# A change to a kernel

A Trainium2 kernel in Tile. Each change is traced through the code before it is run; then its result is given, and at the end why.

## The inputs

From the reference program:

~~~python
D_MODEL = 1024
BATCH = 1
SEQ = 256
DEPTH = 2
HEAD_DIM = 64
NSA_HEADS = 8
NSA_KV_HEADS = 2
NSA_GROUP = NSA_HEADS // NSA_KV_HEADS
RET_HEADS = 8
CMP_BLOCK = 32
CMP_STRIDE = 16
CMP_HIDDEN = 256
SEL_BLOCK = 64
N_SELECT = 16
N_LOCAL_SEL = 2
WINDOW = 512
Q_BLOCK = 128
RET_CHUNK = 128
D_FF = 3584
N_EXPERTS = 8
TOP_K = 2
PLE_DIM = 256
EPS = 1e-6
NEG_INF = -1e30
BIG = 1e9
N_DENSE = (DEPTH + 1) // 2
N_MOE = DEPTH // 2
NSA_Q_COLS = NSA_HEADS * HEAD_DIM
NSA_KV_COLS = NSA_KV_HEADS * HEAD_DIM
NSA_GATE_COLS = 3 * NSA_HEADS
RET_COLS = RET_HEADS * HEAD_DIM
SPLIT_SIZES = (NSA_Q_COLS,) + (NSA_KV_COLS,) * 6 + (NSA_GATE_COLS,) + (RET_COLS,) * 4
IN_COLS = NSA_Q_COLS + 6 * NSA_KV_COLS + NSA_GATE_COLS + 4 * RET_COLS
MIX_WIDTH = NSA_Q_COLS + RET_COLS
kernel_name = "hybrid_nsa_retention_moe_ple"
_drawn_inputs = setup_inputs
def setup_inputs(seed: int = 0) -> dict:
    key = jax.random.key(seed)
    k = jax.random.split(key, 21)
    nrm = lambda kk, shape, scale: jax.random.normal(kk, shape, jnp.float32) * scale
    gain = lambda kk, shape: 1.0 + 0.01 * jax.random.normal(kk, shape, jnp.float32)
    return {
        "x": nrm(k[0], (BATCH, SEQ, D_MODEL), 1.0),
        "p": nrm(k[1], (DEPTH, BATCH, SEQ, PLE_DIM), 1.0),
        "w_in": nrm(k[2], (DEPTH, D_MODEL, IN_COLS), D_MODEL ** -0.5),
        "w_out": nrm(k[3], (DEPTH, MIX_WIDTH, D_MODEL), MIX_WIDTH ** -0.5),
        "g_mix": gain(k[4], (DEPTH, D_MODEL)),
        "g_ffn": gain(k[5], (DEPTH, D_MODEL)),
        "g_ple": gain(k[6], (DEPTH, D_MODEL)),
        "g_final": gain(k[7], (D_MODEL,)),
        "cmp_pos": nrm(k[8], (DEPTH, 2, CMP_BLOCK, HEAD_DIM), 0.1),
        "cmp_w1": nrm(k[9], (DEPTH, 2, CMP_BLOCK, HEAD_DIM, CMP_HIDDEN), (CMP_BLOCK * HEAD_DIM) ** -0.5),
        "cmp_w2": nrm(k[10], (DEPTH, 2, CMP_HIDDEN, HEAD_DIM), CMP_HIDDEN ** -0.5),
        "ret_gn": gain(k[11], (DEPTH, RET_COLS)),
        "ffn_gate": nrm(k[12], (N_DENSE, D_MODEL, D_FF), D_MODEL ** -0.5),
        "ffn_up": nrm(k[13], (N_DENSE, D_MODEL, D_FF), D_MODEL ** -0.5),
        "ffn_down": nrm(k[14], (N_DENSE, D_FF, D_MODEL), D_FF ** -0.5),
        "moe_router": nrm(k[15], (N_MOE, D_MODEL, N_EXPERTS), D_MODEL ** -0.5),
        "moe_gate": nrm(k[16], (N_MOE, N_EXPERTS, D_MODEL, D_FF), D_MODEL ** -0.5),
        "moe_up": nrm(k[17], (N_MOE, N_EXPERTS, D_MODEL, D_FF), D_MODEL ** -0.5),
        "moe_down": nrm(k[18], (N_MOE, N_EXPERTS, D_FF, D_MODEL), D_FF ** -0.5),
        "ple_proj": nrm(k[19], (DEPTH, PLE_DIM, D_MODEL), PLE_DIM ** -0.5),
        "ple_gate": nrm(k[20], (DEPTH, D_MODEL, D_MODEL), D_MODEL ** -0.5),
    }
def setup_inputs(seed=0):
    import zlib
    import numpy as np
    out = dict(_drawn_inputs(seed))
    spreads = {}
    factors = {'g_ple': 200.0, 'g_final': 188.901, 'ret_gn': 10.033, 'g_ffn': 5.103, 'cmp_pos': 3.239}
    for name, (base, spread) in spreads.items():
        noise = np.random.default_rng([zlib.crc32(name.encode()), seed]).standard_normal(out[name].shape)
        drawn = base * np.exp(spread * noise) if base else spread * noise
        out[name] = __import__('jax').numpy.asarray(drawn.astype(out[name].dtype))
    for name, factor in factors.items():
        out[name] = (out[name] * factor).astype(out[name].dtype)
    return out
~~~

## The kernel

This version passes the check below. Parts that the changes do not touch are left out, as marked.

~~~python
from contextlib import ExitStack
import numpy as np
import concourse.bass as bass
import concourse.tile as tile
from concourse import mybir
from concourse._compat import with_exitstack
F32 = mybir.dt.float32
F32R = mybir.dt.float32r
I32 = mybir.dt.int32
AF = mybir.ActivationFunctionType
ALU = mybir.AluOpType
AX = mybir.AxisListType
S, D, FF, NE, PLE = 256, 1024, 3584, 8, 256
DEPTH = 2
KC = D // 128
NT = S // 128
FCH = FF // 512
# ... lines 18 to 24 stand in the diff
    c = {}
    c["ident"] = np.eye(128, dtype=np.float32)
    p = np.arange(128)[:, None]
    k = np.arange(256)[None, :]
# ... lines 29 to 62 left out
    c["tri"] = (np.arange(128)[:, None] < np.arange(128)[None, :]).astype(np.float32)
    c["slots"] = np.broadcast_to(np.arange(128, dtype=np.float32)[None], (128, 128)).copy()
    e = np.arange(8)
    c["tie"] = np.broadcast_to((e[None, :] < e[:, None]).astype(np.float32).reshape(1, 64), (128, 64)).copy()
    names = ("ident", "qscale", "slopes", "cdist", "cmask", "comb", "vmask", "dist", "tri", "slots", "tie")
    small = {n: c.pop(n) for n in names}
    c["pack"] = np.concatenate([small[n] for n in names], axis=1)
    at, o = {}, 0
    for n in names:
        at[n] = (o, o + small[n].shape[1])
# ... lines 73 to 75 left out
def trunk(ctx: ExitStack, tc: tile.TileContext, a, cst, at, out, stop=None):
# ... lines 77 to 79 left out
    base = ctx.enter_context(tc.tile_pool(name="base", bufs=1))
    rawp = ctx.enter_context(tc.tile_pool(name="rawp", bufs=RAWS))
    hip = ctx.enter_context(tc.tile_pool(name="hip", bufs=PARTS))
    lop = ctx.enter_context(tc.tile_pool(name="lop", bufs=PARTS))
    nrm = ctx.enter_context(tc.tile_pool(name="nrm", bufs=1))
    small = ctx.enter_context(tc.tile_pool(name="small", bufs=2))
    psw = ctx.enter_context(tc.tile_pool(name="psw", bufs=4, space=bass.MemoryType.PSUM))
    psa = ctx.enter_context(tc.tile_pool(name="psa", bufs=4, space=bass.MemoryType.PSUM))
    def bank(n=512):
        w = psw.tile([128, 512], F32, name="w")
        return w
# ... lines 91 to 93 left out
    h = base.tile([128, NT, D], F32, name="h")
    pack = base.tile([128, cst["pack"].shape[1]], F32, name="pack")
    K = {n: pack[:, o0:o1] for n, (o0, o1) in at.items()}
    ident = K["ident"]
# ... lines 98 to 103 stand in the diff
        N.gains()
        for n in range(2):
            N.half(0, n)
    def rest_in(N):
        nc.sync.dma_start(h[:, 1], a["x"][0, 128:256, :])
        for n in range(2):
            N.half(1, n)
        nc.sync.dma_start(pack[:, 128:], cst["pack"][:, 128:])
        rows = nrm.tile([128, 128], F32, name="junk")
        nc.vector.memset(rows, 0.0)
        nc.scalar.dma_start(rows[0:8], a["ret_gn"].rearrange("i (c p) -> (i c) p", p=128))
        nc.scalar.dma_start(rows[8:72], a["cmp_pos"].rearrange("i k (j a) d -> (i k j) (a d)", a=2))
        return rows
    def transpose_rows(rows):
# ... lines 118 to 123 stand in the diff
        v = raw[:, :n].rearrange("p (a b) -> p a b", b=shape[1])
        nc.sync.dma_start(v, src)
        return raw, v
    def split(raw, shape, step=1):
        n = shape[0] * shape[1]
        hi = hip.tile([128, 2048], F32R, name="hi")
        lo = lop.tile([128, 2048], F32R, name="lo")
        for j in range(2 // step):
            c = slice(j * step * n // 2, (j + 1) * step * n // 2)
            nc.scalar.copy(hi[:, c], raw[:, c])
            nc.vector.tensor_tensor(lo[:, c], raw[:, c], hi[:, c].bitcast(F32), op=ALU.subtract)
        return tuple(x[:, :n].rearrange("p (a b) -> p a b", b=shape[1]) for x in (hi, lo))
    def weights(src, shape, pool=rawp, step=1):
        raw, _ = load(src, shape, pool)
        return split(raw, shape, step)
    def part(w, kk, cols=slice(None)):
        return pair(w, slice(None), kk, cols)
# ... lines 141 to 148 left out
    def pair(x, *ix):
        return x[0].__getitem__(ix), x[1].__getitem__(ix)
    def rsqrt(v, n):
# ... lines 152 to 155 left out
        nc.vector.tensor_scalar(x, v, EPS, None, op0=ALU.add)
        nc.vector.tensor_scalar(it, x.bitcast(I32), 1, None, op0=ALU.arith_shift_right)
        nc.vector.tensor_scalar(y.bitcast(I32), it, -1.0, float(0x5f3759df), op0=ALU.mult, op1=ALU.add)
        for _ in range(3):
            nc.vector.tensor_tensor(w, y, y, op=ALU.mult)
            nc.vector.scalar_tensor_tensor(w, w, -0.5, x, op0=ALU.mult, op1=ALU.mult)
            nc.vector.scalar_tensor_tensor(y, w, 1.5, y, op0=ALU.add, op1=ALU.mult)
        return y
    class Norm:
        def __init__(self, src):
            self.src = src
            self.g = nrm.tile([128, D], F32, name="gb")
            self.x = None
            self.ss = small.tile([128, NT, 2], F32, name="ss")
        def gains(self):
            nc.sync.dma_start(self.g, bass.AP(tensor=self.src.tensor, offset=self.src.offset, ap=[[0, 128], [1, D]]))
            return self
        def half(self, t, n):
            if self.x is None:
                self.x = nrm.tile([128, NT, D], F32, name="xn")
            ns = slice(n * 512, (n + 1) * 512)
            nc.vector.tensor_tensor(self.x[:, t, ns], h[:, t, ns], self.g[:, ns], op=ALU.mult)
            junk = nrm.tile([128, 512], F32, name="junk")
            nc.scalar.activation(junk, h[:, t, ns], AF.Square, scale=1.0 / 32.0, accum_out=self.ss[:, t, n:n + 1])
        def begin(self):
            self.hi = nrm.tile([128, KC, S], F32R, name="xhi")
            self.lo = nrm.tile([128, KC, S], F32R, name="xlo")
            return self.hi, self.lo
        def tile(self, t):
            q = slice(t * 128, (t + 1) * 128)
            for b in range(KC // 4):
                p = bank()
                for j in range(4):
                    k = 4 * b + j
                    nc.tensor.transpose(p[:, j * 128:(j + 1) * 128], self.x[:, t, k * 128:(k + 1) * 128], ident)
                pv = p.rearrange("p (k s) -> p k s", k=4)
                ks = slice(4 * b, 4 * b + 4)
                nc.scalar.copy(self.hi[:, ks, q], pv)
                nc.vector.tensor_tensor(self.lo[:, ks, q], pv, self.hi[:, ks, q].bitcast(F32), op=ALU.subtract)
        def factors(self, t, times=()):
            x, y, w, v = (small.tile([128, 1], F32, name="r1_" + c) for c in "xywv")
            it = small.tile([128, 1], I32, name="r1_i")
            ss = self.ss[:, t]
            nc.vector.scalar_tensor_tensor(x, ss[:, 0:1], EPS, ss[:, 1:2], op0=ALU.add, op1=ALU.add)
            nc.vector.tensor_scalar(it, x.bitcast(I32), 1, None, op0=ALU.arith_shift_right)
            nc.vector.tensor_scalar(y.bitcast(I32), it, -1.0, float(0x5f3759df), op0=ALU.mult, op1=ALU.add)
            nc.vector.scalar_tensor_tensor(w, y, y, x, op0=ALU.mult, op1=ALU.mult)
            nc.vector.scalar_tensor_tensor(y, w, -3.0, y, op0=ALU.add, op1=ALU.mult)
            nc.vector.scalar_tensor_tensor(w, y, y, x, op0=ALU.mult, op1=ALU.mult)
            nc.vector.scalar_tensor_tensor(v, w, -40.0 / 3.0, w, op0=ALU.add, op1=ALU.mult)
            nc.vector.scalar_tensor_tensor(y, v, 80.0, y, op0=ALU.add, op1=ALU.mult)
            r = small.tile([128, 1 + len(times)], F32, name=f"r{t}")
            for j, c in enumerate((1.0,) + tuple(times)):
                nc.vector.tensor_scalar(r[:, j:j + 1], y, c * -3.0 / 256.0, None, op0=ALU.mult)
            return [r[:, j:j + 1] for j in range(1 + len(times))]
    def along(rs):
        p = bank()
        for t in range(NT):
            d = small.tile([128, 128], F32, name="diag")
            nc.vector.tensor_scalar(d, ident, rs[t], None, op0=ALU.mult)
            nc.tensor.matmul(p[:, t * 128:(t + 1) * 128], ones, d, start=True, stop=True)
        R = nrm.tile([128, S], F32, name="R")
        nc.vector.tensor_copy(R, p[:, 0:S])
        return R
    def to_pair(pool, src, shape, name, bufs=None):
        hi = pool.tile(shape, F32R, name=name + "h", bufs=bufs)
        lo = pool.tile(shape, F32R, name=name + "l", bufs=bufs)
        nc.scalar.copy(hi, src)
        nc.vector.tensor_tensor(lo, src, hi.bitcast(F32), op=ALU.subtract)
        return hi, lo
# ... lines 226 to 232 left out
        held = []
# ... lines 234 to 253 left out
    def residual(N, rs=None):
        def finish(t, n, p):
            hs = h[:, t, n * 512:(n + 1) * 512]
# ... lines 257 to 262 left out
    def mixer(i, pool, N, after, between, then):
        x = N.begin()
        N.tile(0)
# ... lines 266 to 285 left out
        for t in range(NT):
            o = bank()
            proj(w, [(o, slice(0, 512), t, True)])
            if t == 0:
                between()
                N.tile(1)
# ... lines 292 to 332 left out
        for kv in range(2):
# ... lines 334 to 344 left out
            nc.scalar.copy(b, pu[:, 0:256])
            us.append(b)
        w = cols(1536, 280)
        pv = [acc(), acc()]
        jobs = [(pv[t][:, 0:280], slice(0, 280), t, True) for t in range(NT)]
        proj(w, jobs, (0,))
        pt = bank()
        for kv in range(2):
            for c in range(2):
                o = (kv * 2 + c) * 32
                nc.tensor.matmul(pt[:, o:o + 32], us[kv][:, c * 128:(c + 1) * 128], K["comb"], start=True, stop=True)
# ... lines 356 to 360 left out
        for t in range(NT):
            nc.vector.tensor_scalar(vsw[:, t].rearrange("p b c -> p (b c)"), pv[t][:, 0:256], rs[t], None, op0=ALU.mult)
            nc.scalar.activation(gates[:, t], pv[t][:, 256:280], AF.Exp, scale=f[t][1])
        nc.vector.tensor_scalar(gates, gates, 1.0, None, op0=ALU.add)
        nc.vector.reciprocal(gates, gates)
        gv = gates.rearrange("p t (b g r) -> p t b r g", b=3, g=2)
        pc = bank()
# ... lines 368 to 377 left out
        pvr = bank()
        hr = pool.tile([128, 2, 4, 32], F32, name="hr")
        nc.vector.tensor_copy(hr, hid[:, 1, :, None, :].to_broadcast([128, 2, 4, 32]))
        for c in range(2):
            nc.tensor.matmul(pvr[:, 0:64], hr[:, c].rearrange("p r n -> p (r n)"), w2[:, 1, c, :],
                             start=(c == 0), stop=(c == 1))
# ... lines 384 to 390 stand in the diff
                nc.tensor.matmul(ps[:, t * 128 + c * 32:t * 128 + c * 32 + 32], qT[:, c, t * 128:(t + 1) * 128],
                                 kcz, start=True, stop=True)
        lc = pool.tile([128, NT, 4, 2, 16], F32, name="hr")
        for t in range(NT):
            nc.vector.tensor_tensor(lc[:, t].rearrange("p c g n -> p (c g) n"),
                                    ps[:, t * 128:(t + 1) * 128].rearrange("p (h n) -> p h n", n=16),
                                    K["cdist"][:, None, t * 16:(t + 1) * 16].to_broadcast([128, 8, 16]), op=ALU.add)
        mc = pool.tile([128, 16], F32, name="mc")
        lcv = lc.rearrange("p t c g n -> p (t c g) n")
        nc.vector.tensor_tensor(lcv, lcv, K["slopes"][:, :, None].to_broadcast([128, 16, 16]), op=ALU.mult)
        nc.vector.tensor_reduce(mc, lcv, axis=AX.X, op=ALU.min)
        nc.vector.tensor_tensor(lcv, lcv, mc[:, :, None].to_broadcast([128, 16, 16]), op=ALU.subtract)
        nc.scalar.activation(lcv, lcv, AF.Exp, scale=-1.0)
        cm = K["cmask"].rearrange("p (t n) -> p t n", n=16)
# ... lines 405 to 408 left out
        nc.vector.tensor_reduce(sc, lcv, axis=AX.X, op=ALU.add)
# ... lines 410 to 415 left out
        for t in range(NT):
            nk = 128 * (t + 1)
            po = acc()
            pov = po.rearrange("p (c q) -> p c q", c=4)
            for bi, br in enumerate((2, 1)):
                for g in range(2):
                    P = pool.tile([128, 4, nk], F32, name="P", bufs=3)
                    mn = small.tile([128, 4], F32, name="mn")
                    sm = small.tile([128, 4], F32, name="sm")
                    for c2 in range(2):
# ... lines 426 to 431 left out
                        for j in range(2):
                            c = 2 * c2 + j
                            nc.vector.tensor_tensor_reduce(P[:, c], plv[:, j], K["dist"][:, 256 - nk:256], slope(g, c),
                                                           3e38, ALU.add, ALU.min, mn[:, c:c + 1])
                            nc.scalar.activation(P[:, c], P[:, c], AF.Exp, bias=mn[:, c:c + 1], scale=-1.0,
                                                 accum_out=sm[:, c:c + 1])
                    nc.vector.tensor_scalar(sm, sm, 1e-30, None, op0=ALU.max)
                    nc.vector.reciprocal(sm, sm)
                    nc.vector.tensor_tensor(sm, sm, gv[:, t, br, :, g], op=ALU.mult)
                    for c in range(4):
                        nc.vector.tensor_scalar(P[:, c], P[:, c], sm[:, c:c + 1], None, op0=ALU.mult)
                    for kc in range(t + 1):
                        pp = acc()
                        for c in range(4):
                            nc.tensor.transpose(pp[:, c * 128:(c + 1) * 128], P[:, c, kc * 128:(kc + 1) * 128], ident)
                        pT = pool.tile([128, 512], F32, name="pT", bufs=2)
                        if (g + kc) % 2:
                            nc.vector.tensor_copy(pT, pp)
                        else:
                            nc.scalar.copy(pT, pp)
                        nc.tensor.matmul(po[g * 64:(g + 1) * 64, :], vsw[:, kc, br - 1, g * 64:(g + 1) * 64], pT,
                                         start=(bi == 0 and kc == 0), stop=False, tile_position=(0, 64 * g),
                                         skip_group_check=True)
            if t == 0:
# ... lines 456 to 469 stand in the diff
                    for c in range(4)])
        qrT = pool.tile([128, 4, S], F32, name="qrT")
        for c2 in range(2):
            nc.scalar.copy(qrT[:, 2 * c2:2 * c2 + 2].rearrange("p c s -> p (c s)"), wb[c2])
        wk = cols(2328, 512)
        wb = [bank(), bank()]
        proj_t(wk, [(wb[c // 2][:, (c % 2) * 256:(c % 2 + 1) * 256], slice(c * 128, (c + 1) * 128), c % 2 == 0)
                    for c in range(4)])
        krT = nrm.tile([128, 4, S], F32, name="gb")
        for c2 in range(2):
            nc.scalar.copy(krT[:, 2 * c2:2 * c2 + 2].rearrange("p c s -> p (c s)"), wb[c2])
        wg_ = cols(2840, 512)
        wb = [bank(), bank()]
        jobs = [(wb[t], slice(0, 512), t, True) for t in range(2)]
        proj(wg_, jobs, (0,))
        proj(wg_, jobs, (1,), qk)
        sg = pool.tile([128, NT, 512], F32, name="qT")
        for t in range(NT):
            th = pool.tile([128, 512], F32, name="th")
            nc.scalar.activation(th, wb[t], AF.Tanh, scale=f[t][2])
            nc.vector.scalar_tensor_tensor(sg[:, t], th, 1.0, wb[t], op0=ALU.add, op1=ALU.mult)
        dec = nrm.tile([128, 2048], F32, name="xn")
# ... lines 492 to 513 left out
        for t in range(NT):
            p = acc()
            for hd in range(8):
                c, s = hd // 2, hd % 2
                e = slice(hd * 64, hd * 64 + 64)
# ... lines 519 to 523 left out
            nc.vector.tensor_reduce(mu, pw, axis=AX.X, op=ALU.add)
            nc.vector.tensor_scalar(mu, mu, 1.0 / 64, None, op0=ALU.mult)
            ce = cens[:, t]
            nc.vector.tensor_tensor(ce, pw, mu[:, :, None].to_broadcast([128, 8, 64]), op=ALU.subtract)
            sq = pool.tile([128, 8, 64], F32, name="th")
            nc.scalar.activation(sq, ce, AF.Square, scale=f[t][3])
            nc.vector.tensor_reduce(var[:, t], sq, axis=AX.X, op=ALU.add)
            cen.append(ce)
# ... lines 532 to 538 stand in the diff
        for t in range(NT):
            ce = cen[t]
            ri = rsqrt(var[:, t], 8)
            nc.vector.tensor_scalar(ri, ri, rs[t], f[t][2], op0=ALU.mult, op1=ALU.mult)
            nc.vector.tensor_tensor(ce, ce, ri[:, :, None].to_broadcast([128, 8, 64]), op=ALU.mult)
            cf = ce.rearrange("p h e -> p (h e)")
            nc.vector.tensor_tensor(cf, cf, sg[:, t], op=ALU.mult)
            p = bank()
            for c in range(4):
                nc.tensor.transpose(p[:, c * 128:(c + 1) * 128], cf[:, c * 128:(c + 1) * 128], ident)
            pw = p.rearrange("p (c q) -> p c q", c=4)
            q = slice(t * 128, (t + 1) * 128)
            for c in range(4):
                g = gT[:, 4 * i + c:4 * i + c + 1]
                nc.scalar.activation(mr_[0][:, c, q], pw[:, c], AF.Copy, scale=g)
                nc.vector.scalar_tensor_tensor(mr_[1][:, c, q], pw[:, c], g, mr_[0][:, c, q].bitcast(F32),
                                               op0=ALU.mult, op1=ALU.subtract)
        for _ in prod:
            pass
    def dense(i, pool, keep, N, after):
        x = N.begin()
        N.tile(0)
        N.tile(1)
# ... lines 562 to 564 left out
        wd = a["ffn_down"][f].rearrange("(k p) n -> p k n", p=128)
        def up(m):
            pb = {}
            for nm, src in (("g", wg), ("u", wu)):
                pb[nm] = [bank(), bank()]
                for u in range(2):
                    w = weights(src[:, 4 * u:4 * u + 4, m * 512:(m + 1) * 512], (4, 512))
                    for c in range(4):
                        o = pb[nm][c // 2][:, (c % 2) * 256:(c % 2 + 1) * 256]
                        for kk in range(4):
                            mm3(o, part(w, kk, slice(c * 128, (c + 1) * 128)),
                                pair(x, slice(None), 4 * u + kk), start=(u == 0 and kk == 0 and c % 2 == 0),
# ... lines 577 to 579 left out
            hs = []
            for c2 in range(2):
                sg = pool.tile([128, 512], F32, name="fs", bufs=2)
                nc.vector.tensor_tensor(sg.rearrange("p (c s) -> p c s", c=2), pb["g"][c2].rearrange("p (c s) -> p c s", c=2),
                                        R[0][:, None, :].to_broadcast([128, 2, S]), op=ALU.mult)
                nc.scalar.activation(sg, sg, AF.Silu)
                pr = pool.tile([128, 512], F32, name="fp", bufs=2)
                nc.vector.tensor_tensor(pr, sg, pb["u"][c2], op=ALU.mult)
                hs.append(to_pair(pool, pr, [128, 512], "fh", bufs=4))
            return hs
        H, rs, R = {}, [], []
        def scales():
            rs.extend(N.factors(t)[0] for t in range(NT))
            R.append(along(rs))
        def lhs(k, t):
            o = (k % 2) * 256 + t * 128
            return pair(H[k // 4][(k // 2) % 2], slice(None), slice(o, o + 128))
        down = accumulate(lambda u: wd[:, 2 * u:2 * u + 2, :], 4 * FCH, lhs, residual(after(), rs))
        for m in range(FCH):
            H[m] = up(m)
            if m:
                next(down)
                next(down)
        pp = ple_proj(i, pool, keep)
# ... lines 604 to 618 stand in the diff
            for n in range(2):
                o = bank()
                for kk in range(2):
                    mm3(o, pair(pT, slice(None), slice(kk * 256 + t * 128, kk * 256 + (t + 1) * 128)),
                        part(w, kk, slice(n * 512, (n + 1) * 512)), start=(kk == 0), stop=(kk == 1))
                nc.scalar.activation(pp[:, t, n * 512:(n + 1) * 512], o, AF.Copy, scale=0.5)
        return pp
    def ple(i, pool, N, pp, after, loaded=()):
        x = N.begin()
        N.tile(0)
        nxt = after()
        rs = []
        def second():
            N.tile(1)
            rs.extend(N.factors(t, (0.5,)) for t in range(NT))
        wg = a["ple_gate"][i].rearrange("(k p) n -> p k n", p=128)
        def finish(t, n, p):
            g = pool.tile([128, 512], F32, name="pg", bufs=2)
            nc.scalar.activation(g, p, AF.Tanh, scale=rs[t][1])
            nc.vector.scalar_tensor_tensor(g, g, 1.0, pp[:, t, n * 512:(n + 1) * 512], op0=ALU.add, op1=ALU.mult)
            hs = h[:, t, n * 512:(n + 1) * 512]
            nc.vector.tensor_tensor(hs, hs, g, op=ALU.add)
            nxt.half(t, n)
# ... lines 642 to 648 stand in the diff
        rs = []
# ... lines 650 to 660 stand in the diff
        sel = pool.tile([128, NT, NE], F32R, name="sel")
        lg = pool.tile([128, NT, NE], F32, name="lg")
        lT = rp.tile([NE, S], F32, name="lT")
        tie = K["tie"].rearrange("p (e f) -> p e f", f=NE)
        plt = bank()
        for t in range(NT):
            q = slice(t * 128, (t + 1) * 128)
            xt = []
            for b in range(KC // 4):
                p = bank()
# ... lines 671 to 683 stand in the diff
            rk = rp.tile([128, NE], F32, name="rk", bufs=2)
            mine = lg[:, t, :, None].to_broadcast([128, NE, NE])
            other = lg[:, t, None, :].to_broadcast([128, NE, NE])
            nc.vector.tensor_tensor(c1, other, mine, op=ALU.is_gt)
            nc.vector.tensor_tensor(c2, other, mine, op=ALU.is_equal)
            nc.vector.tensor_tensor(c2, c2, tie, op=ALU.mult)
            nc.vector.tensor_tensor(c1, c1, c2, op=ALU.add)
            nc.vector.tensor_reduce(rk, c1, axis=AX.X, op=ALU.add)
            nc.vector.tensor_scalar(sel[:, t], rk, 1.5, None, op0=ALU.is_lt)
            pp = bank()[:, 0:NE]
            nc.tensor.matmul(pp, tri[:, 0], sel[:, t], start=True, stop=(t == 0))
            if t:
# ... lines 696 to 701 stand in the diff
        def weigh():
            gate = gates[:, :, :, 0]
            mx = pool.tile([128, NT], F32, name="mx")
            nc.vector.tensor_reduce(mx, lg, axis=AX.X, op=ALU.max)
            nc.vector.tensor_tensor(gate, lg, mx[:, :, None].to_broadcast([128, NT, NE]), op=ALU.subtract)
            nc.scalar.activation(gate, gate, AF.Exp)
            nc.vector.tensor_tensor(gate, gate, sel.bitcast(F32), op=ALU.mult)
            nc.vector.tensor_reduce(mx, gate, axis=AX.X, op=ALU.add)
            nc.vector.reciprocal(mx, mx)
            nc.vector.tensor_tensor(gate, gate, mx[:, :, None].to_broadcast([128, NT, NE]), op=ALU.mult)
            for t in range(NT):
                nc.vector.tensor_copy(gates[:, t, :, 1], rs[t].to_broadcast([128, NE]))
            ov = pool.tile([128, NT * NE], F32, name="ov")
            nc.vector.tensor_scalar(ov, pos.rearrange("p t e -> p (t e)"), CAP - 0.5, None, op0=ALU.is_gt)
            ov1 = pool.tile([128, 1], F32, name="ov1")
            nc.vector.tensor_reduce(ov1, ov, axis=AX.X, op=ALU.add)
            pov = bank()
            nc.tensor.matmul(pov[:, 0:1], ones, ov1, start=True, stop=True)
            nc.vector.tensor_copy(ovi, pov[:, 0:1])
        wg, wu = (a[n][f].rearrange("e (k p) n -> e p k n", p=128) for n in ("moe_gate", "moe_up"))
        wd = a["moe_down"][f].rearrange("e (k p) n -> e p k n", p=128)
        def experts(shift, xp, raws, nb):
            def select(e2):
                sm = xp.tile([128, NT, 2, 128], F32R, name="selm")
                for t in range(NT):
                    for j in range(2):
                        e = 2 * e2 + j
                        if shift:
                            nc.vector.tensor_scalar(sm[:, t, j], K["slots"], float(shift), pos[:, t, e:e + 1],
                                                    op0=ALU.add, op1=ALU.is_equal)
                        else:
# ... lines 733 to 746 stand in the diff
                    for t in range(NT):
                        nc.tensor.matmul(p[:, 2 * j:2 * j + 2], sm[:, t, j].bitcast(F32), gates[:, t, 2 * e2 + j],
# ... lines 749 to 754 stand in the diff
                    p = bank()
                    for kk in range(2):
                        k = 2 * k2 + kk
                        for t in range(NT):
                            nc.tensor.matmul(p[:, kk * 256:(kk + 1) * 256], src[:, t, k * 128:(k + 1) * 128],
                                             sm[:, t].rearrange("p j s -> p (j s)"), start=(t == 0), stop=(t == NT - 1))
                    pk = p.rearrange("p (k j s) -> p k j s", k=2, j=2)
                    for j in range(2):
                        dst = xg[j][v][:, 2 * k2:2 * k2 + 2]
                        nc.scalar.copy(dst, pk[:, :, j])
            def column(src, e, m, xg):
                o = bank()
                for u in range(2):
                    w = weights(src[e, :, 4 * u:4 * u + 4, m * 512:(m + 1) * 512], (4, 512), raws, 2)
                    for kk in range(4):
                        k = 4 * u + kk
                        mm3(o, pair(xg[e % 2], slice(None), k), part(w, kk), start=(k == 0), stop=(k == KC - 1))
                return o
            def turn(sg):
# ... lines 774 to 809 stand in the diff
                for k2 in range(KC // 2):
# ... lines 811 to 829 stand in the diff
                pd = [acc(), acc()]
                for m in range(FCH):
                    og = column(wg, e, m, G[3])
# ... lines 833 to 852 stand in the diff
            experts(0, xp, rawp, 2)
        def overflow():
            flag = nc.values_load(ovi[0:1, 0:1], min_val=0, max_val=128 * NT * NE)
# ... lines 856 to 861 stand in the diff
            nc.sync.dma_start(out[0, t * 128:(t + 1) * 128, :], h[:, t])
    def row(name, i):
        return a[name][i:i + 1, :]
# ... lines 865 to 870 stand in the diff
            return box[key]
        return make
    for i in range(DEPTH):
        loaded = ()
        with tc.tile_pool(name="mixp", bufs=1) as pool:
            N = box["mix"]
            mixer(i, pool, N, later("ffn", row("g_ffn", i)),
                  (lambda: rows.append(rest_in(N))) if i == 0 else lambda: None,
# ... lines 879 to 881 left out
        with ExitStack() as ctx1:
            def open_pool(name):
                return ctx1.enter_context(tc.tile_pool(name=name, bufs=1))
            if i % 2 == 0:
                keep = open_pool("keep")
# ... lines 887 to 903 stand in the diff
                later("mix", row("g_mix", i + 1) if i + 1 < DEPTH else a["g_final"]), loaded)
        if stop == f"ple{i}":
            return finish()
    N = box["mix"]
    for t in range(NT):
        r = N.factors(t)[0]
        for n in range(2):
            y = N.x[:, t, n * 512:(n + 1) * 512]
            if n:
                nc.vector.tensor_scalar(y, y, r, None, op0=ALU.mult)
            else:
                nc.scalar.activation(y, y, AF.Copy, scale=r)
            nc.sync.dma_start(out[0, t * 128:(t + 1) * 128, n * 512:(n + 1) * 512], y)
def arrays_of(inputs):
# ... lines 918 to 920 left out
    q = q.reshape(DEPTH, D, 2, 4, 64).transpose(0, 1, 3, 2, 4).reshape(DEPTH, D, 512)
    a["w_in"] = np.concatenate((vr, kw, ks, kc, vc, q, vs, vw, gl, qr, kr, gr), axis=2)
    w = a["w_out"].copy()
    w[:, :512] = a["w_out"][:, :512].reshape(DEPTH, 2, 4, 64, D).transpose(0, 2, 1, 3, 4).reshape(DEPTH, 512, D)
    a["w_out"] = w
    return a
def build(nc, a, stop=None):
# ... lines 928 to 932 left out
    cs, at = shape_constants()
    cst = {n: dram("cst_" + n, v) for n, v in cs.items()}
    out = nc.dram_tensor("out_y", (1, S, D), F32, kind="ExternalOutput").ap()
    with tile.TileContext(nc) as tc:
        trunk(tc, args, cst, at, out, stop=stop)
# ... lines 938 to 945 left out
~~~

## The check

Each version is built for the chip and then run in the instruction-level simulator with its race detector on. The run must end, and the outputs must be finite and agree with the reference within bounds. A version can fail by a data race, a semaphore race, a deadlock, NaN or inf, wrong values, a read of memory that it has not written, or a refusal by the build. The simulator fills memory that was never written with NaN and refuses most reads of bytes that still belong to an earlier tile. Tile gives a tile its slot at its first write; tiles of one tag take their slots in the order in which the code first writes them, while other ready work may be reordered; a deadlock over slots is found when the kernel is built.

## Change 1, to the kernel above

~~~diff
--- before.py
+++ after.py
@@ -18,7 +18,7 @@
 CAP = 128
 BIG = 1e30
 EPS = 1e-6
-RAWS, PARTS = 7, 3
+RAWS, PARTS = 8, 3
 def slope(g, r):
     return 2.0 ** -(g * 4 + r + 1)
 def shape_constants():
@@ -98,6 +98,8 @@
     gT = base.tile([128, 128], F32, name="gT")
     ones = base.tile([128, 128], F32, name="ones")
     nc.vector.memset(ones, 1.0)
+    tri = base.tile([128, 2, 128], F32R, name="tri")
+    rt = base.tile([128, KC, NE], F32, name="rt")
     def residual_in(N):
         nc.sync.dma_start(h[:, 0], a["x"][0, 0:128, :])
         nc.scalar.dma_start(ident, cst["pack"][:, 0:128])
@@ -118,6 +120,8 @@
         pg = bank()
         nc.tensor.transpose(pg[:, 0:128], rows, ident)
         nc.scalar.copy(gT, pg[:, 0:128])
+        nc.scalar.copy(tri[:, 0], K["tri"])
+        nc.scalar.copy(tri[:, 1], ones)
     def load(src, shape, pool=rawp):
         n = shape[0] * shape[1]
         raw = pool.tile([128, 2048], F32, name="raw")
@@ -384,7 +388,7 @@
         vb = pool.tile([128, 8, 64], F32, name="th")
         nc.vector.tensor_tensor(vb, pvr[:, None, 0:64].to_broadcast([128, 8, 64]),
                                 K["vmask"][:, :, None].to_broadcast([128, 8, 64]), op=ALU.mult)
-        mn_ = [pool.tile([128, 4, S], F32R, name="mn" + z) for z in "hl"]
+        mns = []
         ps = acc()
         for t in range(NT):
             for c in range(4):
@@ -456,14 +460,15 @@
                 ppt = acc()
                 for t2 in range(NT):
                     nc.tensor.transpose(ppt[:, t2 * 128:(t2 + 1) * 128], lc[:, t2].rearrange("p c g n -> p (c g n)"), ident)
-                pcT = pool.tile([128, NT, 128], F32, name="pcT")
+                pcT = pool.tile([128, NT, 128], F32, name="us0")
                 nc.scalar.copy(pcT.rearrange("p t q -> p (t q)"), ppt[:, 0:256])
             for c in range(4):
                 nc.tensor.matmul(pov[:, c], vb[:, 2 * c:2 * c + 2].rearrange("p g d -> p (g d)"), pcT[:, t],
                                  start=False, stop=(c == 3), skip_group_check=True)
-            q = slice(t * 128, (t + 1) * 128)
-            nc.scalar.copy(mn_[0][:, :, q], pov)
-            nc.vector.tensor_tensor(mn_[1][:, :, q], pov, mn_[0][:, :, q].bitcast(F32), op=ALU.subtract)
+            mn_ = [pool.tile([128, 4, 128], F32R, name=z) for z in (("kz1", "kz2") if t else ("mnh", "mnl"))]
+            nc.scalar.copy(mn_[0], pov)
+            nc.vector.tensor_tensor(mn_[1], pov, mn_[0].bitcast(F32), op=ALU.subtract)
+            mns.append(mn_)
         wq = cols(1816, 512)
         wb = [bank(), bank()]
         proj_t(wq, [(wb[c // 2][:, (c % 2) * 256:(c % 2 + 1) * 256], slice(c * 128, (c + 1) * 128), c % 2 == 0)
@@ -532,7 +537,8 @@
         mr_ = [pool.tile([128, 4, S], F32R, name=z) for z in ("vr", "xs")]
         wo = a["w_out"][i].rearrange("(k p) n -> p k n", p=128)
         prod = accumulate(lambda u: wo[:, 2 * u:2 * u + 2, :], KC,
-                            lambda k, t: pair(mn_ if k < 4 else mr_, slice(None), k % 4, slice(t * 128, (t + 1) * 128)),
+                            lambda k, t: (pair(mns[t], slice(None), k) if k < 4 else
+                                          pair(mr_, slice(None), k - 4, slice(t * 128, (t + 1) * 128))),
                             residual(after()))
         next(prod)
         next(prod)
@@ -604,15 +610,15 @@
         for _ in down:
             pass
         return pp
-    def ple_proj(i, pool, keep):
-        pin = pool.tile([128, NT, PLE], F32, name="pin")
+    def ple_proj(i, pool, keep, name="pT", bufs=1):
+        pin = nrm.tile([128, NT, PLE], F32, name="junk")
         nc.sync.dma_start(pin, a["p"][i, 0].rearrange("(t p) d -> p t d", p=128))
         pb = bank()
         for c in range(2):
             for t in range(NT):
                 nc.tensor.transpose(pb[:, c * 256 + t * 128:c * 256 + (t + 1) * 128],
                                     pin[:, t, c * 128:(c + 1) * 128], ident)
-        pT = to_pair(pool, pb, [128, 512], "pT")
+        pT = to_pair(pool, pb, [128, 512], name, bufs)
         w = weights(a["ple_proj"][i].rearrange("(k p) n -> p k n", p=128), (2, 1024))
         pp = keep.tile([128, NT, D], F32, name="pp")
         for t in range(NT):
@@ -642,7 +648,7 @@
         for _ in accumulate(lambda u: wg[:, 2 * u:2 * u + 2, :], KC,
                             lambda k, t: pair(x, slice(None), k, slice(t * 128, (t + 1) * 128)), finish, second, loaded):
             pass
-    def moe(i, pool, N):
+    def moe(i, pool, N, N2, aside):
         f = i // 2
         xhi = nrm.tile([128, NT, D], F32R, name="xhi")
         xlo = nrm.tile([128, NT, D], F32R, name="xlo")
@@ -650,11 +656,6 @@
         gates = pool.tile([128, NT, NE, 2], F32, name="gate")
         pos = pool.tile([128, NT, NE], F32, name="pos")
         ovi = pool.tile([128, 1], I32, name="ovi")
-        tri = pool.tile([128, 2, 128], F32R, name="tri")
-        nc.scalar.copy(tri[:, 0], K["tri"])
-        nc.scalar.copy(tri[:, 1], ones)
-        rt = pool.tile([128, KC, NE], F32, name="rt")
-        nc.sync.dma_start(rt, a["moe_router"][f].rearrange("(k p) e -> p k e", p=128))
         rtr = ExitStack()
         rp = rtr.enter_context(tc.tile_pool(name="rtr", bufs=1))
         pl = acc()
@@ -671,13 +672,14 @@
                 for j in range(4):
                     k = 4 * b + j
                     nc.tensor.transpose(p[:, j * 128:(j + 1) * 128], N.x[:, t, k * 128:(k + 1) * 128], ident)
-                xt.append(rp.tile([128, 4, 128], F32, name="xft", bufs=2))
+                xt.append(rp.tile([128, 4, 128], F32, name="xft", bufs=4))
                 nc.scalar.copy(xt[b].rearrange("p j s -> p (j s)"), p)
             for k in range(KC):
                 nc.tensor.matmul(pl[0:NE, q], rt[:, k, :], xt[k // 4][:, k % 4], start=(k == 0), stop=(k == KC - 1))
             nc.scalar.copy(lT[:, q], pl[0:NE, q])
             rs.append(N.factors(t)[0])
             nc.tensor.transpose(plt[:, t * NE:(t + 1) * NE], lT[:, q], ident[0:NE, 0:NE])
+        for t in range(NT):
             nc.vector.tensor_scalar(lg[:, t], plt[:, t * NE:(t + 1) * NE], rs[t], None, op0=ALU.mult)
             c1 = rp.tile([128, NE, NE], F32, name="c1", bufs=2)
             c2 = rp.tile([128, NE, NE], F32, name="c2", bufs=2)
@@ -696,6 +698,7 @@
                 nc.tensor.matmul(pp, tri[:, 1], sel[:, 0], start=False, stop=True)
             nc.vector.scalar_tensor_tensor(pos[:, t], pp, 1.0, sel[:, t].bitcast(F32), op0=ALU.add, op1=ALU.mult)
             nc.vector.tensor_scalar(pos[:, t], pos[:, t], -1.0, None, op0=ALU.add)
+        for t in range(NT):
             nc.scalar.copy(xhi[:, t], N.x[:, t])
             nc.vector.tensor_tensor(xlo[:, t], N.x[:, t], xhi[:, t].bitcast(F32), op=ALU.subtract)
         rtr.close()
@@ -733,14 +736,8 @@
                             nc.vector.tensor_scalar(sm[:, t, j], K["slots"], pos[:, t, e:e + 1], None, op0=ALU.is_equal)
                 xg = [[xp.tile([128, KC, 128], F32R, name="xg" + z, bufs=nb + 1) for z in "hl"] for j in range(2)]
                 return [sm, None, None, xg]
-            def slots(e2, G):
+            def factors(e2, G):
                 sm = G[0]
-                G[1] = sT = xp.tile([128, 2, S], F32R, name="selt", bufs=nb)
-                p = bank()
-                for j in range(2):
-                    for t in range(NT):
-                        nc.tensor.transpose(p[:, j * 256 + t * 128:j * 256 + (t + 1) * 128], sm[:, t, j].bitcast(F32), ident)
-                nc.scalar.copy(sT.rearrange("p j s -> p (j s)"), p)
                 G[2] = gs = xp.tile([128, 2, 3], F32, name="gs", bufs=nb)
                 p = bank()
                 for j in range(2):
@@ -749,6 +746,14 @@
                                          start=(t == 0), stop=(t == NT - 1))
                 nc.vector.tensor_copy(gs[:, :, 0:2], p[:, 0:4].rearrange("p (j c) -> p j c", j=2))
                 nc.vector.tensor_tensor(gs[:, :, 2], gs[:, :, 0], gs[:, :, 1], op=ALU.mult)
+            def back(G):
+                sm = G[0]
+                G[1] = sT = xp.tile([128, 2, S], F32R, name="selt")
+                p = bank()
+                for j in range(2):
+                    for t in range(NT):
+                        nc.tensor.transpose(p[:, j * 256 + t * 128:j * 256 + (t + 1) * 128], sm[:, t, j].bitcast(F32), ident)
+                nc.scalar.copy(sT.rearrange("p j s -> p (j s)"), p)
             def gather(G, k2):
                 sm, _, _, xg = G
                 for v, src in enumerate((xhi, xlo)):
@@ -774,36 +779,27 @@
                 p = bank()
                 for c in range(4):
                     nc.tensor.transpose(p[:, c * 128:(c + 1) * 128], sg[:, c * 128:(c + 1) * 128], ident)
-                return to_pair(xp, p, [128, 512], "fh", bufs=2)
-            def down(e, m, hT, pd):
+                return to_pair(xp, p, [128, 512], "fh", bufs=nb)
+            def down(e, m, hT, pd, step=2):
                 for u in range(2):
-                    w = weights(wd[e, :, 4 * m + 2 * u:4 * m + 2 * u + 2, :], (2, 1024), raws, 2)
+                    w = weights(wd[e, :, 4 * m + 2 * u:4 * m + 2 * u + 2, :], (2, 1024), raws, step)
                     for kk in range(2):
                         c = 2 * u + kk
                         for n in range(2):
                             mm3(pd[n], pair(hT, slice(None), slice(c * 128, (c + 1) * 128)),
                                 part(w, kk, slice(n * 512, (n + 1) * 512)),
                                 start=(m == 0 and c == 0), stop=(m == FCH - 1 and c == 3))
-            def leave(e, pd, gs):
-                j = e % 2
-                y = (xp if shift else nrm).tile([128, 2, D], F32R, name="xn")
-                yh, yl = y[:, 0], y[:, 1]
-                for n in range(2):
-                    ns = slice(n * 512, (n + 1) * 512)
-                    nc.scalar.activation(yh[:, ns], pd[n], AF.Copy, scale=gs[:, j, 2:3])
-                    nc.vector.scalar_tensor_tensor(yl[:, ns], pd[n], gs[:, j, 2:3], yh[:, ns].bitcast(F32),
-                                                   op0=ALU.mult, op1=ALU.subtract)
-                return yh, yl
-            def scatter(e, y, sT):
-                for t in range(NT):
-                    for n in range(2):
-                        ns = slice(n * 512, (n + 1) * 512)
-                        p = bank()
-                        st = sT[:, e % 2, t * 128:(t + 1) * 128]
-                        nc.tensor.matmul(p, st, y[0][:, ns], start=True, stop=False)
-                        nc.tensor.matmul(p, st, y[1][:, ns], start=False, stop=True)
-                        hs = h[:, t, ns]
-                        nc.vector.tensor_tensor(hs, p, hs, op=ALU.add)
+            def leave(e, n, pd, gs, y):
+                g = gs[:, e % 2, 2:3]
+                nc.scalar.activation(y[0], pd[n], AF.Copy, scale=g)
+                nc.vector.scalar_tensor_tensor(y[1], pd[n], g, y[0].bitcast(F32), op0=ALU.mult, op1=ALU.subtract)
+            def scatter(e, t, n, y, sT):
+                p = bank()
+                st = sT[:, e % 2, t * 128:(t + 1) * 128]
+                nc.tensor.matmul(p, st, y[0], start=True, stop=False)
+                nc.tensor.matmul(p, st, y[1], start=False, stop=True)
+                hs = h[:, t, n * 512:(n + 1) * 512]
+                nc.vector.tensor_tensor(hs, p, hs, op=ALU.add)
             prev = left = None
             def routed(e2):
                 G = select(e2)
@@ -811,19 +807,32 @@
                     gather(G, k2)
                 if not e2 and not shift:
                     weigh()
-                slots(e2, G)
+                factors(e2, G)
+                if shift:
+                    back(G)
                 return G
-            def finish_prev():
-                e, m, hT, pd, g = prev
-                down(e, m, hT, pd)
-                return (e, leave(e, pd, g[2]), g[1]) if m == FCH - 1 else None
             def drain():
                 e, m, sg, pd, g = prev
-                down(e, m, turn(sg), pd)
-                scatter(e, leave(e, pd, g[2]), g[1])
+                down(e, m, turn(sg), pd, 1)
+                if shift:
+                    for n in range(2):
+                        y = xp.tile([128, 2, 512], F32R, name="y")
+                        y = y[:, 0], y[:, 1]
+                        leave(e, n, pd, g[2], y)
+                        for t in range(NT):
+                            scatter(e, t, n, y, g[1])
+                    return
+                y = [xp.tile([128, 2, 512], F32R, name="xg" + z, bufs=nb + 1) for z in "hl"]
+                y = [(v[:, 0], v[:, 1]) for v in y]
+                for n in range(2):
+                    leave(e, n, pd, g[2], y[n])
+                for t in range(NT):
+                    for n in range(2):
+                        scatter(e, t, n, y[n], g[1])
+                        N2.half(t, n)
             G = nxt = routed(0)
             for e in range(NE):
-                if nb == 1 and e and e % 2 == 0:
+                if shift and e and e % 2 == 0:
                     drain()
                     prev, nxt = None, routed(e // 2)
                 G = nxt if e % 2 == 0 else G
@@ -833,20 +842,35 @@
                     if prev is not None:
                         prev = prev[:2] + (turn(prev[2]),) + prev[3:]
                     if left is not None:
-                        scatter(*left)
+                        pe, y, sT = left
                         left = None
+                        for t in range(NT):
+                            for n in range(2):
+                                scatter(pe, t, n, y[n], sT)
                     ou = column(wu, e, m, G[3])
                     sg = xp.tile([128, 512], F32, name="fs", bufs=nb)
                     nc.scalar.activation(sg, og, AF.Silu, scale=G[2][:, e % 2, 1:2])
                     nc.vector.tensor_tensor(sg, sg, ou, op=ALU.mult)
-                    if nb > 1 and e % 2 and e + 1 < NE:
-                        if m == 1:
-                            nxt = select(e // 2 + 1)
-                            slots(e // 2 + 1, nxt)
-                        elif 2 <= m < 6:
-                            gather(nxt, m - 2)
+                    if not shift:
+                        if m == 2 and e % 2 == 0:
+                            back(G)
+                        if e % 2 and e + 1 < NE:
+                            if m == 1:
+                                nxt = select(e // 2 + 1)
+                                factors(e // 2 + 1, nxt)
+                            elif 2 <= m < 6:
+                                gather(nxt, m - 2)
+                        if e == NE - 1 and m == 2:
+                            aside(xp)
                     if prev is not None:
-                        left = finish_prev()
+                        pe, pm, hT, ppd, g = prev
+                        down(pe, pm, hT, ppd)
+                        if pm == FCH - 1:
+                            y = nrm.tile([128, 2, 2, 512], F32R, name="xn")
+                            y = [(y[:, n, 0], y[:, n, 1]) for n in range(2)]
+                            for n in range(2):
+                                leave(pe, n, ppd, g[2], y[n])
+                            left = (pe, y, g[1])
                     prev = (e, m, sg, pd, G)
             drain()
         with tc.tile_pool(name="exp", bufs=1) as xp:
@@ -856,6 +880,9 @@
             with tc.tile_pool(name="ovf", bufs=1) as xp, tc.tile_pool(name="raw2", bufs=1) as rp:
                 with tc.If(flag > 0):
                     experts(CAP, xp, rp, 1)
+                    for t in range(NT):
+                        for n in range(2):
+                            N2.half(t, n)
         return overflow
     def finish():
         for t in range(NT):
@@ -865,6 +892,7 @@
     box = {"mix": Norm(row("g_mix", 0))}
     residual_in(box["mix"])
     rows = []
+    nc.sync.dma_start(rt, a["moe_router"][0].rearrange("(k p) e -> p k e", p=128))
     def later(key, src):
         def make():
             box[key] = Norm(src).gains()
@@ -887,17 +915,15 @@
                 with tc.tile_pool(name="ffnp", bufs=1) as pool:
                     pp = dense(i, pool, keep, box["ffn"], later("ple", row("g_ple", i)))
             else:
-                overflow = moe(i, open_pool("moep"), box["ffn"])
-                keep = open_pool("keep")
-                with tc.tile_pool(name="projp", bufs=1) as pool:
-                    pp = ple_proj(i, pool, keep)
+                pool = open_pool("moep")
+                kept = []
                 later("ple", row("g_ple", i))()
+                overflow = moe(i, pool, box["ffn"], box["ple"],
+                               lambda xp: kept.append(ple_proj(i, xp, pool, "fh", 2)))
+                pp = kept[0]
                 wg = a["ple_gate"][i].rearrange("(k p) n -> p k n", p=128)
                 loaded = [load(wg[:, 2 * u:2 * u + 2, :], (2, 1024))[0] for u in range(4)]
                 overflow()
-                for t in range(NT):
-                    for n in range(2):
-                        box["ple"].half(t, n)
             if stop == f"ffn{i}":
                 return finish()
             ple(i, open_pool("plep"), box["ple"], pp,
~~~

### Trace

1. The hunks, in order.
- `RAWS` 7 to 8: one more 8192-byte slot in `rawp`.
- `tri` and `rt` move to `base`; `tri` is written in `transpose_rows`, `rt` by a DMA after `residual_in`.
- `mn_` becomes one pair per `t`, tags `mnh`/`mnl` and `kz1`/`kz2`; `pcT` takes tag `us0`; the `lhs` lambda follows.
- `ple_proj`: `pin` moves to `nrm` tag `junk`; `pT` takes its name and `bufs` from the caller.
- `moe`: `xft` gets 4 slots; the router loop splits in three.
- `slots` splits into `factors` and `back`; `selt` drops to the pool's one slot; `fh` gets `bufs=nb`.
- `leave`, `scatter` and `drain` work by halves; the last `y` uses tags `xgh`/`xgl`; `N2.half` is called in `drain` and in the `If`.
- The ple `Norm` is built before `moe`; `ple_proj` runs as `aside` at e=7, m=2.

2. Space. `rawp` adds 8192 bytes for the whole kernel, `tri` 1024 and `rt` 256. The mixer saves 4096 on `mn_` (two tiles of 4096 become two of 2048) and 1024 on `pcT`, a net growth of 4352. In the expert phase `pp` (8192) and the raw slot arrive, and `selt` gives back 2048. In the overflow phase `y` falls from 8192 to 4096 and `fh` from four slots of 2048 to two. Many mixer tiles lie in left-out lines, so no total can be formed.

3. `tri` and `rt`. Both halves of `tri` are written once `pack[:, 128:]` has been loaded in `rest_in`; the call of `transpose_rows` is left out, but `gT`, written there, is already read in layer 0's mixer. With DEPTH 2 the only expert layer has `f` = 0, which matches `a["moe_router"][0]`.

4. `pcT` under `us0`. The `us` tiles are read by `matmul(pt[:, o:o + 32], us[kv]...)`, before the t loop. Both shapes are 256 fp32 columns. The line naming `b` is left out; in the printed lines no reader of `us` follows.

5. `kz1`/`kz2`. They are taken at the end of t=1, after every score matmul of t=1 stands in the code. Their earlier tenants are in left-out lines; no printed line after the attention loop reads them. The lambda gives `mns[t][v][:, k]`, shape [128, 128], for k 0 to 3, and `mr_[v][:, k - 4, q]` for k 4 to 7, equal to the old `k % 4`.

6. Does the early `gains()` of N2 lock tag `gb`? `nrm` has one slot per tag. The ffn `g` is read only in `half`, called during the mixer's residual, so the slot frees before `moe`. N2's `g` is last read in the `If`; the next `gb` tile comes from `after()` in `ple`, later. `ss` has two slots: N's is last read in `N.factors(t)` in the router, N2's is first written in `drain`, and the mix norm's takes N's freed slot.

7. Router PSUM. `psw` has four slots. `plt = bank()` is first written after t=0's two `p` tiles and is now read only in the second loop. Trip t=1 needs two more `p` tiles, each freed by its `nc.scalar.copy`, so at most three are live. In the second loop `pp` follows the `lg` read. `rs[t]` uses tags `r0`, `r1` with two slots, and N2's factors come in `ple`, after `weigh`.

8. `selt` with one slot. `back(G)` runs at even e, m=2. The scatter of expert e−1, the last reader of the older `sT`: `leave` at (e, 0), scatter at (e, 1), before (e, 2). First read of the new `sT`: expert e's `leave` at (e+1, 0), where `left = (pe, y, g[1])` and `g` is the list `G`, whose entry 1 was set at (e, 2). For e=0 that is written at (0, 2) and read at (1, 1). For e=7 `drain` reads the `sT` of (6, 2).

9. `selm` with one slot. `sm` of pair 0 is read by gather, `factors` and `back` at (0, 2); the next `select` comes at (1, 1). All readers precede the new write. `gs` keeps two slots: pair p+1 is written at (odd e, 1), and pair p−1 was last read by `leave` at (e−1, 0).

10. `fh` at e=7, m=2. Order: `turn` makes tile A; `aside` makes `pT` as tile B under the same tags with `bufs` 2; then `down` reads A. B takes the slot of the m=1 tile, consumed by `down` at m=1. At m=3 tile C needs a slot; A's is freed by `down` at (7, 2). B's readers are the `mm3` calls inside `ple_proj`. Banks: `og` and `ou` are released by Silu and the multiply before `aside`; `pb` is drained by ScalarE and VectorE, each `o` by ScalarE. No cycle forms.

11. `pin` under `junk`: 2×256 fp32 = 2048 bytes, the size of the [128, 512] `junk`. Its transposes precede the `half` calls in `drain`. In layer 0 `dense` calls `ple_proj` before `for _ in down`, where the halves presumably run; each `junk` tile has only its own writer.

12. `drain` borrowing `xg`. Tags `xgh`, `xgl` have three slots of 4096 bytes; [128, 2, 512] fp32 is 4096. Pair 3's expert-6 tile takes the slot freed after expert 4, and its expert-7 tile takes expert 5's after (5, 6). At `drain` all are read out, so both `y` tiles find slots. `y[0]` is the `xgh` tile and serves n=0 as high and low part, `y[1]` serves n=1; `leave(e, n, pd, g[2], y[n])` writes both before `scatter`.

13. Tag `xn`. N.x is last read by the third router loop, before the first `y` at (1, 0). Expert 6's `y` is written at (7, 0) and read at (7, 1). N2.x is first written in `drain`, after that. Each `N2.half(t, n)` follows `scatter(7, t, n)`, the last add to that quarter of `h`. The reshaped `y[:, n, 0]`, `y[:, n, 1]` are [128, 512] each.

14. Overflow branch. Mean load is 256×2/8 = 64 tokens per expert against `CAP` 128, so the branch is probably skipped; N2.x and `ss` are then already written by `drain`. If taken, `self.x` exists, so `half` rewrites it. Would `accum_out` add onto the old sum? The Trainium skill does not say how the accumulator is reset; each call is a separate activation with its own output column. New: `junk` is a tile of outer pool `nrm` first written inside the `If`. Its slot is free there, and the builder's handling is not in the printed lines. With `fh` at one slot, `turn` is followed by `down` before the next `turn`; `y` at one slot is scattered before n=1 writes.

15. Weighing. No slot cycle, unwritten read or index fault follows from the printed lines. The open risks are a refusal for SBUF space (8192 more bytes throughout, `pp` now alive beside `exp`) and the unseen tenants of `kz1`, `kz2`, `us0`. The riskiest new access is the scatter's read of the single-slot `sT`, closed by `if m == 2 and e % 2 == 0: back(G)`, which falls after the old pair's last scatter at m=1. The version is expected to pass; a build refusal is the likeliest alternative.

Verdict before the run: it passes the check (chance of passing: 66 in 100).

### Result

The version deadlocked.

~~~text
DeadlockException: Deadlock detected!
Tile selm_16898 (needed by I-16899, InstTensorScalarPtr from kernel.py::733) is waiting for a slot of tag 'selm' (without tag= or offset=, a tile's tag is its name) of pool 'ovf' (bufs=1); all of that tag's slots are held by selm_15059.
Tile xn_14235 (needed by I-14236, InstActivation from kernel.py::794) is waiting for a slot of tag 'xn' (without tag= or offset=, a tile's tag is its name) of pool 'nrm' (bufs=1); all of that tag's slots are held by xn_13165.
Tile raw_14425 (needed by I-14426, InstDMACopy from kernel.py::129) is waiting for a slot of tag 'raw' (without tag= or offset=, a tile's tag is its name) of pool 'raw2' (bufs=1); all of that tag's slots are held by raw_14397.
Tile hi_14399 (needed by I-14401, InstTensorCopy from kernel.py::137) is waiting for a slot of tag 'hi' (without tag= or offset=, a tile's tag is its name) of pool 'hip' (bufs=3); all of that tag's slots are held by hi_14305, hi_14323, hi_14381.
If the tiles on a line above must be live at the same time, raise bufs= for their tag or give some of them another tag.
  line 969, in kernel: feed = build(nc, arrays_of(inputs))
  line 962, in build: with tile.TileContext(nc) as tc:
~~~

## Trying a fix

The message's second line is the root. `xn_14235`, needed by the `leave` activation, waits for the single `xn` slot of `nrm`, held by `xn_13165`. That holder is `N2.x`, first written in the exp phase's `drain` and needed after `overflow()` by `ple`. When `experts(CAP, xp, rp, 1)` moves from e=0 to e=1, `y = nrm.tile([128, 2, 2, 512], F32R, name="xn")` asks for that slot again. The change dropped the old `(xp if shift else nrm)` choice there. The `selm`, `raw` and `hi` lines are likely work queued behind it. The overflow pass needs storage in `xp`. Working by halves under tag `y`, as `drain` already does, adds no slot; a full-size `y` would add 4096 bytes. `drain`, the only other printed place, already branches on `shift`.

~~~diff
--- before.py
+++ after.py
@@ -866,5 +866,12 @@
                         pe, pm, hT, ppd, g = prev
                         down(pe, pm, hT, ppd)
-                        if pm == FCH - 1:
+                        if pm == FCH - 1 and shift:
+                            for n in range(2):
+                                y = xp.tile([128, 2, 512], F32R, name="y")
+                                y = y[:, 0], y[:, 1]
+                                leave(pe, n, ppd, g[2], y)
+                                for t in range(NT):
+                                    scatter(pe, t, n, y, g[1])
+                        elif pm == FCH - 1:
                             y = nrm.tile([128, 2, 2, 512], F32R, name="xn")
                             y = [(y[:, n, 0], y[:, n, 1]) for n in range(2)]
~~~

No overflow tile asks for `xn` any more. Each `y` half is read by two scatters before the next half is written, and `left` stays None, so e=1 waits on nothing later. The two `pd` pairs fill the four `psa` slots as before, and each scatter bank is freed by its add. Space is unchanged. A hidden risk is a space refusal, or the `junk` and `N2.half` work inside the `If`; both seem less likely than a pass. Chance of passing: 84 in 100.

The patched version passed the check.

The pass confirms that the wait on `xn` was the root: the other waits went with it. Whether the inputs enter the `If` is not shown, and the patched version was not run on a chip. The patch cures the fault and keeps the change. In the overflow pass it gives up the deferred scatter through `left`, and the second half of `y` waits for the first half's scatters. A full-size `y` from `xp`, kept in `left`, would be another possible mend at 4096 more bytes; it was not run.

## Why change 1 failed

The rule behind the message: a tile waits while all slots of its tag are held, and the holders never free their slots when each of them has a use that must come after the waiting write. Here the `N2.half` calls in the `If` use `N2.x` and read `h`, to which the scatters of the waiting `y` tile must add first. Two things protected these lines before the change: `leave` chose `(xp if shift else nrm)`, and `half` of the ple norm was called only after `overflow()`, so its `xn` tile did not yet exist.

On a chip. The build stops while the instructions are being ordered, so no program exists and nothing reaches a chip.

The trace in hindsight. Step 13 followed tag `xn` only through the main run and said "N2.x is first written in `drain`, after that." It never asked who takes `xn` next. Step 14 said "`y` at one slot is scattered before n=1 writes", assuming that every overflow expert ends in `drain`; the guard `if shift and e and e % 2 == 0:` sends only experts 1, 3 and 5 there, and the final call expert 7. Experts 0, 2, 4 and 6 finish in the loop. Step 14 also leaned on the branch being "probably skipped", but it is scheduled at build whatever `flag` holds. Step 12 misnames the `xg` slots: pair 3 is gathered from (5, 2), while expert 5's tile is still live, so its two tiles take the slots of experts 3 and 4; the step's conclusion stands. Step 8 puts the first read of the new `sT` at `leave`, which reads `gs` and not `sT`; the first read is the scatter at (e+1, 1), and its conclusion stands too. Step 15's "No slot cycle" is false. The space refusal that it ranked next was not reported, and the patched version, which adds no space, passed.

To carry over. When a change moves the first write of a long-lived tile earlier, list every tile of its tag first written between that write and the tile's last use, and check that the tag has slots beside it for as many of them as must be live at the same time. Include each path of a helper rerun with other arguments inside a `tc.If`, since that branch is scheduled at build even if it is rarely taken.
